# A change to a kernel

A Trainium2 kernel in raw Bass. Each change is traced through the code before it is run; then its result is given, and at the end why.

## The inputs

From the reference program:

~~~python
D_MODEL = 1024
BATCH = 1
SEQ = 512
DEPTH = 1
HEAD_DIM = 64
NSA_HEADS = 8
NSA_KV_HEADS = 2
NSA_REP = NSA_HEADS // NSA_KV_HEADS
CMP_LEN = 32
CMP_STRIDE = 16
CMP_HID = 256
SEL_LEN = 64
SEL_TOPN = 16
WINDOW = 512
SEL_FORCE = 1e4
MLA_HEADS = 8
Q_LORA = 256
KV_LORA = 128
QK_NOPE = 64
QK_ROPE = 32
V_DIM = 64
ROPE_THETA = 10000.0
N_BUCKETS = 32
MAX_DISTANCE = 2048
PEER_HEADS = 8
PEER_NKEYS = 128
PEER_EXPERTS = PEER_NKEYS * PEER_NKEYS
PEER_QDIM = 256
PEER_TOPK = 16
PEER_CHUNK = 128
Q_BLOCK = 128
EPS = 1e-6
NEG = -1e30
NSA_WIDTH = NSA_HEADS * HEAD_DIM
MLA_WIDTH = MLA_HEADS * V_DIM
KV_WIDTH = NSA_KV_HEADS * HEAD_DIM
IN_SIZES = (NSA_WIDTH,) + (KV_WIDTH,) * 6 + (3 * NSA_HEADS, Q_LORA, KV_LORA, QK_ROPE)
IN_TOTAL = NSA_WIDTH + 6 * KV_WIDTH + 3 * NSA_HEADS + Q_LORA + KV_LORA + QK_ROPE
kernel_name = "hymba_nsa_mla_peer_block"
_drawn_inputs = setup_inputs
def setup_inputs(seed: int = 0) -> dict:
    key = jax.random.key(seed)
    k = jax.random.split(key, 26)
    L = DEPTH
    def nrm(kk, shape, scale):
        return jax.random.normal(kk, shape, jnp.float32) * scale
    def gain(kk, shape):
        return 1.0 + 0.05 * jax.random.normal(kk, shape, jnp.float32)
    positions = (jnp.arange(SEQ, dtype=jnp.int32)[None, :]
                 + jax.random.randint(k[1], (BATCH, 1), 0, 4096, dtype=jnp.int32))
    return {
        "x": nrm(k[0], (BATCH, SEQ, D_MODEL), 1.0),
        "positions": positions,
        "norm1_g": gain(k[2], (L, D_MODEL)),
        "w_in": nrm(k[3], (L, D_MODEL, IN_TOTAL), D_MODEL ** -0.5),
        "cmp_pos": nrm(k[4], (L, CMP_LEN, HEAD_DIM), 0.1),
        "cmp_k_w1": nrm(k[5], (L, CMP_LEN * HEAD_DIM, CMP_HID), (CMP_LEN * HEAD_DIM) ** -0.5),
        "cmp_k_w2": nrm(k[6], (L, CMP_HID, HEAD_DIM), CMP_HID ** -0.5),
        "cmp_v_w1": nrm(k[7], (L, CMP_LEN * HEAD_DIM, CMP_HID), (CMP_LEN * HEAD_DIM) ** -0.5),
        "cmp_v_w2": nrm(k[8], (L, CMP_HID, HEAD_DIM), CMP_HID ** -0.5),
        "t5_bias": nrm(k[9], (N_BUCKETS, NSA_HEADS), 0.5),
        "q_norm_g": gain(k[10], (L, Q_LORA)),
        "w_q_up": nrm(k[11], (L, Q_LORA, MLA_HEADS * (QK_NOPE + QK_ROPE)), Q_LORA ** -0.5),
        "kv_norm_g": gain(k[12], (L, KV_LORA)),
        "w_kv_up": nrm(k[13], (L, KV_LORA, MLA_HEADS * (QK_NOPE + V_DIM)), KV_LORA ** -0.5),
        "grp_norm_nsa": gain(k[14], (L, NSA_WIDTH)),
        "grp_norm_mla": gain(k[15], (L, MLA_WIDTH)),
        "w_out": nrm(k[16], (L, NSA_WIDTH + MLA_WIDTH, D_MODEL), (NSA_WIDTH + MLA_WIDTH) ** -0.5),
        "norm2_g": gain(k[17], (L, D_MODEL)),
        "peer_wq": nrm(k[18], (L, D_MODEL, PEER_HEADS * PEER_QDIM), D_MODEL ** -0.5),
        "peer_keys1": nrm(k[19], (L, PEER_NKEYS, PEER_QDIM // 2), (PEER_QDIM // 2) ** -0.5),
        "peer_keys2": nrm(k[20], (L, PEER_NKEYS, PEER_QDIM // 2), (PEER_QDIM // 2) ** -0.5),
        "peer_u": nrm(k[21], (L, PEER_EXPERTS, D_MODEL), D_MODEL ** -0.5),
        "peer_v": nrm(k[22], (L, PEER_EXPERTS, D_MODEL), PEER_HEADS ** -0.5),
        "final_g": gain(k[23], (D_MODEL,)),
    }
def setup_inputs(seed=0):
    import zlib
    import numpy as np
    out = dict(_drawn_inputs(seed))
    spreads = {}
    factors = {}
    for name, (base, spread) in spreads.items():
        noise = np.random.default_rng([zlib.crc32(name.encode()), seed]).standard_normal(out[name].shape)
        drawn = base * np.exp(spread * noise) if base else spread * noise
        out[name] = jnp.asarray(drawn.astype(out[name].dtype))
    for name, factor in factors.items():
        out[name] = (out[name] * factor).astype(out[name].dtype)
    return out
~~~

## The kernel

This version passes the check below. Parts that the changes do not touch are left out, as marked.

~~~python
from contextlib import ExitStack
import numpy as np
import concourse.bass as bass
from concourse import mybir
F32 = mybir.dt.float32
F32R = mybir.dt.float32r
BF16 = mybir.dt.bfloat16
I32 = mybir.dt.int32
U32 = mybir.dt.uint32
ALU = mybir.AluOpType
ACT = mybir.ActivationFunctionType
X = mybir.AxisListType.X
P = 128
D = 1024
S = 512
QT = S // P
KD = D // P
DH = 64
# ... lines 19 to 33 left out
R_CQ, R_CKV, R_VS, R_VW, R_KR, R_G = 0, 256, 384, 512, 640, 672
# ... lines 35 to 39 left out
NKEYS = 128
TOPK = 16
PH = 8
GT = QT - 1
DT = GT * P
SLOTS = PH * TOPK
# ... lines 46 to 52 left out
class Region:
    def __init__(self, nc, start, end):
        self.nc, self.at, self.end = nc, start, end
    def take(self, name, shape, dt=F32):
        size = int(np.prod(shape[1:])) * (2 if dt == BF16 else 4)
        tensor = self.nc.alloc_sbuf_tensor_at(name, shape, dt, offset=self.at)
        self.at += (size + 31) // 32 * 32
        assert self.at <= self.end, (name, self.at, self.end)
        return tensor
# ... lines 62 to 69 left out
def project(nc, io, m, psum):
    with ExitStack() as ctx:
        sb = m.scratch().take
        m.spent = []
        def sem(name):
            m.spent.append(ctx.enter_context(nc.semaphore(name)))
            return m.spent[-1]
# ... lines 77 to 190 left out
        def _(act):
# ... lines 192 to 196 left out
            def split(i):
                w = ROW_W if i < C0 else D
                act.wait_ge(w_in[i % 2], 16 * (i // 2 + 1))
                if i >= 2:
                    act.wait_ge(tile_mm, i - 1)
                act.activation(w_hi[:, i % 2, 0:w], w_raw[:, i % 2, 0:w], ACT.Copy).then_inc(whi_ok, 1)
# ... lines 203 to 277 left out
        def _(dve):
# ... lines 279 to 283 left out
            def split(i):
                w = ROW_W if i < C0 else D
                dve.wait_ge(whi_ok, i + 1)
                dve.tensor_tensor(w_lo[:, i % 2, 0:w], w_raw[:, i % 2, 0:w], w_hi[:, i % 2, 0:w].bitcast(F32),
                                  ALU.subtract).then_inc(wlo_ok, 1)
            dve.memset(t5x[BUCKETS:BUCKETS + 1, :], NEG).then_inc(neg_ok, 1)
            for t in range(QT):
# ... lines 291 to 295 left out
                dve.tensor_scalar(stat[:, 1, t:t + 1], stat[:, 0, t:t + 1], 1.0 / D, EPS, ALU.mult, ALU.add).then_inc(x_var, 1)
# ... lines 297 to 300 left out
                dve.tensor_scalar(scale[:, t, :], m.eye[:, :], stat[:, 3, t:t + 1], None, ALU.mult).then_inc(x_dg, 1)
# ... lines 302 to 304 left out
            for k in range(KD):
                dve.wait_ge(hhi_ok, k + 1)
                dve.scalar_tensor_tensor(out=h_lo[:, k, :], in0=psum[:, k, :], scalar=g1[:, k:k + 1],
                                         in1=h_hi[:, k, :].bitcast(F32), op0=ALU.mult, op1=ALU.subtract).then_inc(h_ok, 1)
# ... lines 309 to 314 left out
            def angles():
# ... lines 316 to 320 left out
                dve.tensor_scalar(turns[:, 0, :], a, 1 / (2 * np.pi), None, ALU.mult).then_inc(step, 1)
# ... lines 322 to 332 left out
            def norms():
# ... lines 334 to 336 left out
                for t in range(QT):
                    dve.tensor_scalar(lat[:, t, 0:256], m.rows[:, t, R_CQ:R_CKV], m.lstat[:, 2, t:t + 1], None, ALU.mult)
                    dve.tensor_scalar(lat[:, t, 256:384], m.rows[:, t, R_CKV:R_VS], m.lstat[:, 2, QT + t:QT + t + 1],
                                      None, ALU.mult).then_inc(lat_ok, 1)
            def rotate_keys():
# ... lines 342 to 344 left out
                for n, (xx, tt) in enumerate(((k1, cos), (k2, sin), (k1, sin), (k2, cos))):
                    dve.tensor_tensor(kpart[:, n], xx, tt, ALU.mult).then_inc(step, 1)
# ... lines 347 to 350 left out
            def rotate_queries(t):
# ... lines 352 to 355 left out
                for n, (xx, tt) in enumerate(((q1, cos_t), (q2, sin_t), (q1, sin_t), (q2, cos_t))):
                    dve.tensor_tensor(part[:, n, t], xx, tt, ALU.mult).then_inc(step, 1)
# ... lines 358 to 362 left out
            def blocks():
                dve.wait_ge(pair_ok, 128)
                for c in range(2):
                    for g in range(GROUPS):
                        raw = pairs[:, c, g, :]
                        raw = bass.AP(tensor=raw.tensor, offset=raw.offset,
# ... lines 369 to 371 left out
            for j in range(N_COLS):
                if j % 2 == 1:
# ... lines 374 to 377 left out
                    else:
                        dve.tensor_scalar(m.qT[:, j - C_Q, :], psum[:, j, :], NSA_SCALE, None, ALU.mult).then_inc(cols_v, 1)
# ... lines 380 to 431 left out
        def _(pe):
# ... lines 433 to 447 left out
            for k in range(KD):
                pe.wait_ge(wlo_ok, k + 1)
                for t in range(QT):
                    ts = slice(t * P, (t + 1) * P)
                    for b, (lo, hi) in enumerate(((0, S), (S, ROW_W))):
                        for n, (h, w) in enumerate(((h_hi, w_hi), (h_hi, w_lo), (h_lo, w_hi))):
                            mm = pe.matmul(psum[:, 2 * t + b, 0:hi - lo], h[:, k, ts], w[:, k % 2, lo:hi],
                                           start=(k == 0 and n == 0), stop=(k == KD - 1 and n == 2),
                                           skip_group_check=True)
# ... lines 457 to 459 left out
            for j in range(N_COLS):
# ... lines 461 to 464 left out
                hi = w_hi[:, i % 2, :].rearrange("p (k n) -> p k n", k=KD)
                lo = w_lo[:, i % 2, :].rearrange("p (k n) -> p k n", k=KD)
                product3(pe, psum[:, j, :], hi, lo, h_hi, h_lo).then_inc(tile_mm, 1)
# ... lines 468 to 537 left out
def attend(nc, io, m, psum):
# ... lines 539 to 548 left out
    with ExitStack() as ctx:
        sb = m.scratch().take
        def sem(name):
            return ctx.enter_context(nc.semaphore(name))
# ... lines 553 to 564 left out
        t_mm, t_v, t_a, v_mm = sem("t_mm"), sem("t_v"), sem("t_a"), sem("v_mm")
# ... lines 566 to 581 left out
        def copy_out(eng, u):
            i, b, g = units[u]
            eng.wait_ge(t_mm, u + 1)
# ... lines 585 to 596 left out
            else:
                nc.scalar.activation(dst, src, ACT.Copy).then_inc(t_a, 1)
# ... lines 599 to 605 left out
        def _(pe):
# ... lines 607 to 624 left out
            def turn(u):
# ... lines 626 to 636 left out
                mm.then_inc(t_mm, 1)
            def values(u):
# ... lines 639 to 654 left out
                for n in range(i + 1):
                    for k, h in enumerate(heads):
                        if b < 3:
                            lo = (R_VS, R_VW)[b - 1] + h // half * DH
# ... lines 659 to 675 left out
        def _(act):
            for s in range(n_units + DRAIN + 1):
                if s < n_units:
                    i, b, h = units[s]
                    act.wait_ge(s_in, s + 1)
                    if s >= RING:
                        act.wait_ge(t_mm, s - RING + 1)
# ... lines 683 to 690 left out
                if s > DRAIN and s - DRAIN - 1 in finish:
# ... lines 692 to 697 left out
                    act.activation(m.o_hi[:, 4 * c:4 * c + 4, i * P:(i + 1) * P],
                                   og[:, o % 2, :].rearrange("p (k n) -> p k n", k=4), ACT.Copy).then_inc(ohi_ok, 1)
# ... lines 700 to 716 left out
        def _(dve):
# ... lines 718 to 722 left out
            def factor(u):
                i, b, h = units[u]
                dve.wait_ge(e_ok, u + 1)
                gate = m.gate[:, i, :].rearrange("p (h b) -> p b h", b=3)
# ... lines 727 to 735 left out
                if u >= RING:
                    dve.wait_ge(t_mm, u - RING + 1)
# ... lines 738 to 741 left out
            dve.tensor_scalar(gate0, gate0, m.seen[:, 0:1], None, ALU.mult).then_inc(seen_ok, 1)
            dve.wait_ge(seen_ok, 1)
            for s in range(n_units + DRAIN + 1):
                if s < n_units:
# ... lines 746 to 751 left out
                    if b == 0:
# ... lines 753 to 758 left out
                        dve.tensor_tensor(out, out, top[:, s, :].unsqueeze(2).to_broadcast([P, 4, N_CMP]),
                                          ALU.subtract).then_inc(s_in, 1)
# ... lines 761 to 782 left out
def output(nc, io, m, psum):
    with ExitStack() as ctx:
        sb = m.scratch().take
        def sem(name):
            return ctx.enter_context(nc.semaphore(name))
# ... lines 788 to 799 left out
        y_sq, y_var, y_std, y_rs, y_dg, yT_mm, hi_ok, lo_ok = (
            sem("y_sq"), sem("y_var"), sem("y_std"), sem("y_rs"), sem("y_dg"), sem("yT_mm"), sem("hi_ok"), sem("lo_ok"))
# ... lines 802 to 804 left out
        def _(sp):
# ... lines 806 to 812 left out
            for t in range(QT):
                sp.wait_ge(y_ok, 2 * QT + 2 * t + 2)
                sp.dma_start(io.x2.rearrange("(t p) d -> t p d", p=P)[t], m.x[:, t, :]).then_inc(x2_out, 16)
# ... lines 816 to 820 left out
        def _(act):
            def split(k):
                act.wait_ge(m.wo_in[k % 2], 16 * (k // 2 + 1))
                act.activation(w_hi[:, k, :], m.wo_raw[:, k % 2, :], ACT.Copy).then_inc(wh_ok, 1)
# ... lines 825 to 837 left out
            for c in range(2):
                act.wait_ge(m.wq_in[c], 16)
                act.activation(m.wq_hi[:, c].rearrange("p k n -> p (k n)"), m.wq_raw[:, c].rearrange("p k n -> p (k n)"),
                               ACT.Copy).then_inc(m.wqhi_ok, 1)
            for k in range(KD):
                act.wait_ge(yT_mm, k + 1)
                act.activation(m.h_hi[:, k, :], psum[:, k, :], ACT.Copy, scale=m.gain[:, 1, k:k + 1]).then_inc(hi_ok, 1)
        @block.vector
        def _(dve):
            def split(k):
                dve.wait_ge(wh_ok, k + 1)
                dve.tensor_tensor(w_lo[:, k, :], m.wo_raw[:, k % 2, :], w_hi[:, k, :].bitcast(F32), ALU.subtract
                                  ).then_inc(wl_ok, 1)
            split(0)
            dve.wait_ge(g_mm, 1)
            dve.tensor_scalar(stat[:, 1, :], psum[:, 7, 0:2 * QT], 1.0 / NSA_W, EPS, ALU.mult, ALU.add).then_inc(g_var, 1)
# ... lines 854 to 859 left out
            for c in range(2):
                for j, (t, b) in enumerate(banks):
# ... lines 862 to 865 left out
                    dve.scalar_tensor_tensor(out=xs, in0=psum[:, j, :], scalar=stat[:, 3, 2 * t + c:2 * t + c + 1],
                                             in1=xs, op0=ALU.mult, op1=ALU.add).then_inc(y_ok, 1)
# ... lines 868 to 877 left out
            dve.scalar_tensor_tensor(out=m.h_tok[:, :], in0=m.x[:, GT, :], scalar=stat2[:, 3, GT:GT + 1],
                                     in1=g2_row[:, :], op0=ALU.mult, op1=ALU.mult).then_inc(m.htok_ok, 1)
# ... lines 880 to 884 left out
            for k in range(KD):
                dve.wait_ge(hi_ok, k + 1)
                dve.scalar_tensor_tensor(out=m.h_lo[:, k, :], in0=psum[:, k, :], scalar=m.gain[:, 1, k:k + 1],
                                         in1=m.h_hi[:, k, :].bitcast(F32), op0=ALU.mult, op1=ALU.subtract
                                         ).then_inc(lo_ok, 1)
        @block.tensor
        def _(pe):
            def product(j, k, start, stop):
                t, b = banks[j]
                ts, bs = slice(t * P, (t + 1) * P), slice(b * S, (b + 1) * S)
                for n, (o, w) in enumerate(((m.o_hi, w_hi), (m.o_hi, w_lo), (m.o_lo, w_hi))):
                    mm = pe.matmul(psum[:, j, :], o[:, k, ts], w[:, k, bs],
                                   start=(start and n == 0), stop=(stop and n == 2), skip_group_check=True)
                return mm
# ... lines 899 to 932 left out
def peer_score(m, t, h, c):
    part, at = {GT: (m.ps_early, 0), 0: (m.ps_early, 1), 1: (m.ps_late, 0), 2: (m.ps_late, 1)}[t]
# ... lines 935 to 985 left out
def peer_scores(nc, io, m, psum):
    with ExitStack() as ctx:
        def sem(name):
            return ctx.enter_context(nc.semaphore(name))
        raw, keys = m.wq_raw, m.keys
        hi = m.wq_hi
        lo = m.wq_lo
        qp = m.qp
        keys_in, raw_in = m.keys_in, m.wq_in
        hi_ok, lo_ok = m.wqhi_ok, m.wqlo_ok
# ... lines 996 to 1005 left out
        def _(sp):
            for c in range(2):
                sp.dma_start(m.u_raw[:, c], io.uT[c]).then_inc(m.u_in[c], 16)
            with sp.Fori(1, rounds) as h:
                for c in range(2):
                    sp.wait_ge(lo_ok, 2 * h - 1 + c)
# ... lines 1012 to 1014 left out
        def _(act):
            def split(h, c):
                act.wait_ge(raw_in[c], 16 * h + 16)
                act.activation(hi[:, c].rearrange("p k n -> p (k n)"), raw[:, c].rearrange("p k n -> p (k n)"),
                               ACT.Copy).then_inc(hi_ok, 1)
            def queries(h, c):
                act.wait_ge(q_mm, 2 * h + 1 + c)
                act.activation(qp[:, c, :], psum[:, c, :], ACT.Copy).then_inc(q_ok, 1)
# ... lines 1023 to 1029 left out
        def _(dve):
            def split(h, c):
                dve.wait_ge(hi_ok, 2 * h + 1 + c)
                dve.tensor_tensor(lo[:, c].rearrange("p k n -> p (k n)"), raw[:, c].rearrange("p k n -> p (k n)"),
                                  hi[:, c].rearrange("p k n -> p (k n)").bitcast(F32), ALU.subtract).then_inc(lo_ok, 1)
# ... lines 1035 to 1051 left out
        def _(pe):
            def turn(h, first):
                for c in range(2):
                    pe.wait_ge(lo_ok, 2 * h + 1 + c)
                    if not first:
                        pe.wait_ge(q_ok, 2 * h - 1 + c)
                    product3(pe, psum[:, c, :], hi[:, c], lo[:, c], m.h_hi, m.h_lo).then_inc(q_mm, 1)
# ... lines 1059 to 1070 left out
N_TILES = NKEYS
ROUNDS = N_TILES // 2
QUAD = 4
CHUNK = P
CHUNKS = DT // CHUNK
QUADS = CHUNK // QUAD
U_BUFS = 4
U_RING = 7
V_RING = 5
ORDER = (0, 2, 1)
WHOLE = 56
PART = 32
# ... lines 1083 to 1089 stand in the diff
def quad_tile(q):
    if q < SPARSER:
        return FIRST_QUAD + q * (DENSER - FIRST_QUAD) // SPARSER
    return DENSER + (q - SPARSER) // 2
TURN_AT = tuple(quad_tile(ch * QUADS) - 1 for ch in range(CHUNKS))
DOTS_AT = ((TURN_AT[0], EARLY_DOTS), (WHOLE, 78), (ROUTED_AT[1], 82), (DENSER, SLOTS))
# ... lines 1096 to 1099 left out
def quads_of(i):
    return [q for q in range(CHUNKS * QUADS) if quad_tile(q) == i]
# ... lines 1102 to 1108 left out
def gates_of(io, first, count):
# ... lines 1110 to 1116 left out
def experts(nc, io, m, psum):
    with ExitStack() as ctx:
        sb = m.scratch().take
        def sem(name):
            return ctx.enter_context(nc.semaphore(name))
        hi = sb("u_hi", [P, 2, KD, P], F32R)
        lo = sb("u_lo", [P, 2, KD, P], F32R)
        act_out = sb("act_out", [P, 2, DT])
        raw_in = m.u_in + [sem("u_in2"), sem("u_in3")]
        hi_ok, a_mm, a_ok = sem("uhi_ok"), sem("a_mm"), sem("a_ok")
        lo_ok = sem("ulo_ok")
        a_out, w_out = m.a_out, m.w_out
        r_step, routed_ok, g_exp, g_norm, slot_mm, slots_ok = (
            sem("r_step"), sem("routed_ok"), sem("g_exp"), sem("g_norm"), sem("slot_mm"), sem("slots_ok"))
        hot_ok, is1_ok, w_mm, w_ok = sem("hot_ok"), sem("is1_ok"), sem("w_mm"), sem("w_ok")
        iota_ok = sem("iota_ok")
        eid_ok, dot_ok, sact_ok, coef_ok = sem("eid_ok"), sem("dot_ok"), sem("sact_ok"), sem("coef_ok")
        ug_in = [sem(f"ug_in{k}") for k in range(U_RING)]
        block = ctx.enter_context(nc.Block())
        own = slice(SLOTS, 2 * SLOTS)
        def raw(i):
# ... lines 1138 to 1140 left out
        def _(sp):
            def load(i):
# ... lines 1143 to 1145 left out
                elif j is not None:
                    sp.wait_ge(lo_ok, j - WHOLE + 1)
                sp.dma_start(raw(i), io.uT[i]).then_inc(raw_in[u_buf(i)], 16)
            def store(i):
                sp.wait_ge(a_ok, i + 1)
                sp.dma_start(io.acts[i], act_out[:, i % 2, :]).then_inc(a_out[i % 2], 16)
            load(2)
            for i in range(N_TILES):
                if i + 3 < N_TILES:
                    load(i + 3)
                if i == N_TILES - 2:
                    for c in range(2):
                        sp.wait_ge(lo_ok, N_TILES - 6 + c - WHOLE + 1)
                        sp.dma_start(m.v_first[:, c, :, DT:S],
                                     io.v[c * P:(c + 1) * P, :].rearrange("p (k n) -> p k n", k=KD)
                                     ).then_inc(m.v_in[c], 16)
                        sp.wait_ge(a_out[c], 16)
                        sp.wait_ge(dot_ok, SLOTS)
                        sp.dma_start(m.acts_in[:, c, :], io.acts[c]).then_inc(m.a_in[c], 16)
                    for part in range(PARTS):
# ... lines 1166 to 1171 stand in the diff
                      allow_small_or_imprecise_dtypes=True).then_inc(iota_ok, 1)
            pool.iota(m.iota_pairs[:, :, :], pattern=[[2, NKEYS // 2], [1, 2]], base=0, channel_multiplier=0,
                      allow_small_or_imprecise_dtypes=True).then_inc(iota_ok, 1)
            pool.wait_ge(eid_ok, 1)
            for s in range(SLOTS):
                k = s % U_RING
                if s >= U_RING:
                    pool.wait_ge(dot_ok, s - U_RING + 1)
# ... lines 1180 to 1183 left out
        def _(act):
            def split(i):
                act.wait_ge(raw_in[u_buf(i)], 16 * u_loads(i))
                act.activation(hi[:, i % 2], raw(i), ACT.Copy).then_inc(hi_ok, 1)
            def gelu(i):
                c = i % 2
                if i >= 2:
                    act.wait_ge(a_out[c], 16 * (i // 2))
                act.activation(act_out[:, c, :], psum[:, c, 0:DT], ACT.Gelu).then_inc(a_ok, 1)
            def soften(n, first, count):
                act.wait_ge(routed_ok, n)
                cols = slice(first * SLOTS, (first + count) * SLOTS)
                act.activation(m.routed[:, 2, cols], m.routed[:, 2, cols], ACT.Exp).then_inc(g_exp, 1)
            def evict(q):
                ch, n = divmod(q, QUADS)
                act.wait_ge(w_mm, q + 1)
                part, j = divmod(n, PART_QUADS)
                if ch == 1 and j == 0:
                    act.wait_ge(w_out[part], 16)
                if ch == 2 and n == 2 * PART_QUADS:
                    act.wait_ge(dot_ok, SLOTS)
# ... lines 1205 to 1213 stand in the diff
                if i + 3 in TURN_AT[1:]:
                    soften(2 + TURN_AT.index(i + 3), 1, 1)
                for q in quads_of(i):
                    evict(q)
                    if q < QUADS and (q + 1) % PART_QUADS == 0:
# ... lines 1219 to 1226 stand in the diff
            link = chain.link
            def pick(part):
                cpos = m.cpos[:, :, :].rearrange("p h k -> p (h k)")
                cols = slice(part * SLOTS, (part + 1) * SLOTS)
                row, col = m.rcf[:, 0, :], m.rcf[:, 1, :]
                over, first, far, near = (m.decode[:, n, :] for n in range(4))
                dve.tensor_scalar(m.rc[:, 0, :], cpos, 3, None, ALU.logical_shift_right)
                dve.tensor_copy(m.wheref[:, :, :, :], m.where[:, :, :, :].rearrange("p c h k -> p c (h k)").unsqueeze(3
                                ).to_broadcast([P, 2, SLOTS, 2]))
                link(dve.tensor_scalar(m.rc[:, 1, :], cpos, 7, None, ALU.bitwise_and))
                link(dve.tensor_copy(m.rcf[:, :, :], m.rc[:, :, :]))
                dve.tensor_scalar(first, row, 1.0, 8.0, ALU.is_equal, ALU.mult)
                dve.tensor_scalar(far, row, -1.0, 0.0, ALU.add, ALU.max)
                link(dve.scalar_tensor_tensor(out=near, in0=row, scalar=8.0, in1=col, op0=ALU.mult, op1=ALU.add))
                link(dve.tensor_scalar(over, near, -float(WIDE_TO), 0.0, ALU.add, ALU.max))
                dve.tensor_tensor(m.rcb[:, 0, :], far, over, ALU.add)
                link(dve.tensor_tensor(near, col, over, ALU.subtract))
                link(dve.tensor_tensor(m.rcb[:, 1, :], near, first, ALU.add))
# ... lines 1245 to 1258 left out
                dve.tensor_tensor(m.routed[:, 2, cols].rearrange("p (h k) -> p h k", h=PH), m.ctop[:, :, :],
                                  m.ctop[:, :, 0:1].to_broadcast([P, PH, TOPK]), ALU.subtract).then_inc(routed_ok, 1)
# ... lines 1261 to 1266 left out
            def gate_rows(ch):
                dve.wait_ge(g_exp, ch + 1)
                normalise(1, m.routed[:, 2, own]).then_inc(g_norm, 1)
                if ch == 0:
                    link(normalise(0, m.sgate[:, :]))
            def slots(ch):
                dve.wait_ge(slot_mm, ch + 1)
                if ch:
                    dve.wait_ge(hot_ok, ch * QUADS)
# ... lines 1276 to 1289 left out
            def dot(s):
                k = s % U_RING
                dve.wait_ge(ug_in[k], 16 * (s // U_RING) + 16)
                dve.tensor_tensor_reduce(m.u_rows[:, k, :], m.u_rows[:, k, :], m.h_tok[:, :], 1.0, 0.0,
                                         ALU.mult, ALU.add, m.sdot[:, s:s + 1]).then_inc(dot_ok, 1)
            def rest(i):
                dve.wait_ge(hi_ok, i - WHOLE + 1)
                if i == WHOLE:
                    dve.wait_ge(a_mm, WHOLE)
                dve.tensor_tensor(lo[:, i % 2], raw(i), hi[:, i % 2].bitcast(F32), ALU.subtract).then_inc(lo_ok, 1)
# ... lines 1300 to 1330 left out
            for i in range(TURN_AT[0] - 1, N_TILES):
                if i >= WHOLE:
# ... lines 1333 to 1335 left out
                if i in TURN_AT:
                    slots(TURN_AT.index(i))
# ... lines 1338 to 1342 left out
                            pick(1)
                if i == TURN_AT[1] + 1:
                    pick(1)
                while i >= TURN_AT[0] and s < due(DOTS_AT, i):
                    dot(s)
                    s += 1
# ... lines 1349 to 1354 stand in the diff
        @block.tensor
        def _(pe):
            def tile(i):
                c = i % 2
                if i < WHOLE:
                    pe.wait_ge(raw_in[u_buf(i)], 16 * u_loads(i))
                else:
                    pe.wait_ge(lo_ok, i - WHOLE + 1)
                if i >= 2:
                    pe.wait_ge(a_ok, i - 1)
                if i < WHOLE:
                    for k in range(KD):
                        mm = pe.matmul(psum[:, c, 0:DT], raw(i)[:, k, :], m.h_raw[:, k, :], start=(k == 0), stop=(k == KD - 1))
                else:
                    mm = product3(pe, psum[:, c, 0:DT], hi[:, c], lo[:, c], m.h_hi[:, :, 0:DT], m.h_lo[:, :, 0:DT])
                mm.then_inc(a_mm, 1)
            def turn(ch):
# ... lines 1372 to 1374 left out
                for n in range(3):
                    mm = pe.transpose(psum[:, 4, n * P:(n + 1) * P], m.routed[:, n, own], m.eye[:, :])
                mm.then_inc(slot_mm, 1)
            def gates(q):
                if q >= 2:
                    pe.wait_ge(w_ok, q - 1)
# ... lines 1381 to 1386 left out
            pe.wait_ge(m.hraw_ok, 1)
            for i in range(N_TILES):
                if i in TURN_AT:
                    turn(TURN_AT.index(i))
                tile(i)
# ... lines 1392 to 1397 stand in the diff
    first = max(GROUP * g - 2, 0)
    return first, min(GROUP * g + 2, N_TILES) - first
def combine(nc, io, m, psum):
    with ExitStack() as ctx:
# ... lines 1402 to 1415 stand in the diff
        fg = early.take("final_gain", [P, D])
        gates = Region(nc, shared, early.at).take("gates", [P, 2, PARTS, GROUP, PART])
        v_rows = [early.take(f"v_rows{k}", [P, D]) for k in range(3)]
        v_rows += [sb(f"v_rows{k}", [P, D]) for k in range(3, V_RING)]
# ... lines 1420 to 1428 stand in the diff
            sem("tile_mm"), sem("f_add"), sem("f_sq"), sem("f_var"), sem("f_std"), sem("f_rs"), sem("f_ok"), sem("f_out"))
        rest_in, fg_in = sem("rest_in"), sem("fg_in")
        block = ctx.enter_context(nc.Block())
        order = [GT] + list(range(GT))
        x2_dram = io.x2.rearrange("(t p) d -> p t d", p=P)
        @block.sync
# ... lines 1435 to 1442 stand in the diff
                first, count = group_tiles(g)
                if g >= 3:
                    sp.wait_ge(wa_ok, sum(group_tiles(g - 2)))
                sp.dma_start(gates[:, g % 2, :, 0:count, :], gates_of(io, first, count)).then_inc(g_in[g % 2], 16)
            for c in range(2):
                sp.wait_ge(vlo_ok[c], 1)
            load_gates(1)
            sp.dma_start(x2[:, GT, :], x2_dram[:, GT, :]).then_inc(x2_in, 16)
            for c in range(2):
                sp.wait_ge(m.a_out[c], 16 * ROUNDS)
            for j in range(2, N_TILES):
# ... lines 1454 to 1461 stand in the diff
                sp.wait_ge(f_ok, i + 1)
                sp.dma_start(io.out.rearrange("(t p) d -> t p d", p=P)[t], x2[:, t, :]).then_inc(f_out, 16)
            sp.wait_ge(f_out, 16 * QT)
        @block.gpsimd
        def _(pool):
            def gather(s):
                k = s % V_RING
                if s >= V_RING:
                    pool.wait_ge(acc_ok, s - V_RING + 1)
# ... lines 1471 to 1473 left out
            for c in range(2):
                pool.wait_ge(vlo_ok[c], 1)
                pool.wait_ge(m.a_out[c], 16 * ROUNDS)
            for s in range(SLOTS):
                gather(s)
        @block.scalar
        def _(act):
            def split(r, c, first=False):
                act.wait_ge(v_in[c], 16 * r + 16)
                if first:
                    act.activation(hi[:, c, :].rearrange("p (k n) -> p k n", k=KD), m.v_first[:, c, :, DT:S],
                                   ACT.Copy).then_inc(vhi_ok, 1)
                else:
                    act.wait_ge(o_mm, 2 * r - 1 + c)
# ... lines 1488 to 1494 stand in the diff
                    split(r, c)
            for i, t in enumerate(order):
                act.wait_ge(f_add, i + 1)
                if i:
                    act.wait_ge(f_sq, i)
                else:
                    act.wait_ge(vlo_ok[0], ROUNDS)
                act.activation(junk, x2[:, t, :], ACT.Square, accum_out=stat[:, 0, t:t + 1]).then_inc(f_sq, 1)
                act.wait_ge(f_var, i + 1)
# ... lines 1504 to 1510 stand in the diff
                dve.wait_ge(g_in[g % 2], 16 * (g // 2) + 16)
                gate = m.gates_in[:, :, j, :] if g == 0 else gates[:, g % 2, :, j - group_tiles(g)[0], :]
# ... lines 1513 to 1523 stand in the diff
                                  hi[:, c, :].bitcast(F32).rearrange("p (k n) -> p k n", k=KD), ALU.subtract
                                  ).then_inc(vlo_ok[c], 1)
                dve.wait_ge(wahi_ok, j + 1)
                dve.tensor_tensor(wa_lo[:, c, :], wa[:, c, :], wa_hi[:, c, :].bitcast(F32), ALU.subtract
                                  ).then_inc(walo_ok, 1)
            def accumulate(s):
                k = s % V_RING
                dve.wait_ge(vg_in[k], 16 * (s // V_RING) + 16)
                if s:
                    dve.wait_ge(acc_ok, s)
                else:
# ... lines 1535 to 1546 stand in the diff
                xt = x2[:, t, :].rearrange("p (b n) -> p b n", b=2)
                dve.tensor_tensor(xt, psum[:, 2 * t:2 * t + 2, :], xt, ALU.add).then_inc(f_add, 1)
            for i, t in enumerate(order):
                if i + 1 < QT:
                    add(order[i + 1])
                dve.wait_ge(f_sq, i + 1)
                dve.tensor_scalar(stat[:, 1, t:t + 1], stat[:, 0, t:t + 1], 1.0 / D, EPS, ALU.mult, ALU.add
                                  ).then_inc(f_var, 1)
                dve.wait_ge(f_std, i + 1)
                dve.reciprocal(stat[:, 3, t:t + 1], stat[:, 2, t:t + 1]).then_inc(f_rs, 1)
                dve.wait_ge(f_rs, i + 1)
                dve.scalar_tensor_tensor(out=x2[:, t, :], in0=x2[:, t, :], scalar=stat[:, 3, t:t + 1], in1=fg[:, :],
# ... lines 1559 to 1585 stand in the diff
    base = (nc.sbuf_base + 63) // 64 * 64
    end = nc.sbuf_usable_end
    shared = base + 1 * KB + 64
    late = shared + 32 * KB
    rows = late + 16 * KB
    rest = rows + 16 * KB
    top = Region(nc, base, shared)
    m.eye = top.take("eye", [P, P])
    m.sgate = top.take("sgate", [P, SLOTS])
    m.early = lambda: Region(nc, shared, late)
    m.late = lambda: Region(nc, late, rows)
    m.x = Region(nc, rows, rest).take("x_rows", [P, QT, D])
    kept = Region(nc, rest, end)
# ... lines 1599 to 1606 left out
    m.gate = kept.take("gate", [P, QT, 3 * HEADS])
# ... lines 1608 to 1619 left out
    last = Region(nc, tail, end)
# ... lines 1621 to 1624 left out
    with ExitStack() as own:
        psum = own.enter_context(nc.psum_tensor("psum", [P, 8, S], F32))
        m.wq_in = [own.enter_context(nc.semaphore("wq_in0")), own.enter_context(nc.semaphore("wq_in1"))]
        m.u_in = [own.enter_context(nc.semaphore("u_in0")), own.enter_context(nc.semaphore("u_in1"))]
        m.keys_in = own.enter_context(nc.semaphore("keys_in"))
        m.gain_in = own.enter_context(nc.semaphore("gain_in"))
        m.wo_in = [own.enter_context(nc.semaphore("wo_in0")), own.enter_context(nc.semaphore("wo_in1"))]
        m.b_out, m.b_rep = own.enter_context(nc.semaphore("b_out")), own.enter_context(nc.semaphore("b_rep"))
        m.b_tile, m.pair_ok = own.enter_context(nc.semaphore("b_tile")), own.enter_context(nc.semaphore("pair_ok"))
        m.scratch = lambda: Region(nc, kept.at, end)
# ... lines 1635 to 1638 left out
        m.scratch = lambda: Region(nc, attend_free, tail)
# ... lines 1640 to 1644 left out
        m.v_first = m.early().take("v_first", [P, 2, KD, S])
        dense_at = late
        after = late + 2 * NKEYS * CHUNK * 4
        first = Region(nc, after, tail)
# ... lines 1649 to 1652 left out
        m.htok_ok = own.enter_context(nc.semaphore("htok_ok"))
        m.scratch = lambda: Region(nc, rest, after)
# ... lines 1655 to 1659 left out
        m.wqhi_ok = own.enter_context(nc.semaphore("wqhi_ok"))
        m.wqlo_ok = own.enter_context(nc.semaphore("wqlo_ok"))
        output(nc, io, m, psum)
        m.dense = Region(nc, dense_at, after).take("dense", [P, 2, PARTS, NKEYS, PART])
        before = Region(nc, dense_at, dense_at + 32 * KB)
# ... lines 1665 to 1686 left out
        u_at = end // 32 * 32 - 8 * KB
        act_bytes, h_bytes = 2 * DT * 4, KD * DT * 4
        m.u_raw = Region(nc, u_at, end).take("u_raw", [P, 2, KD, P])
        m.hraw_ok = own.enter_context(nc.semaphore("hraw_ok"))
        m.h_raw = Region(nc, u_at - act_bytes - h_bytes, u_at - act_bytes).take("h_raw", [P, KD, DT])
        assert first.at <= u_at - act_bytes - h_bytes
        peer_scores(nc, io, m, psum)
        slots = Region(nc, work, u_at)
        m.eid = slots.take("eid", [P, SLOTS], U32)
        m.sdot = slots.take("sdot", [P, SLOTS])
        m.sact = m.sdot
        m.coef = m.sdot
        kept_to = slots.at
        m.slot_key = slots.take("slot_key", [P, 2, CHUNK, 2], BF16)
        m.slot_gate = slots.take("slot_gate", [P, 3, CHUNK, 2], BF16)
        m.iota_pairs = slots.take("iota_pairs", [P, NKEYS // 2, 2], BF16)
        m.is1 = slots.take("is1", [P, 2, QUAD, NKEYS], BF16)
        m.hot2 = slots.take("hot2", [P, 2, QUAD, NKEYS], BF16)
        m.hot1 = slots.take("hot1", [P, 2, 3, QUAD, NKEYS], BF16)
        ahead = Region(nc, after, work)
        m.acts_in = ahead.take("acts_in", [P, 2, DT])
        m.gates_in = ahead.take("gates_in", [P, PARTS, 2, PART])
        m.a_out = [own.enter_context(nc.semaphore("a_out0")), own.enter_context(nc.semaphore("a_out1"))]
        m.w_out = [own.enter_context(nc.semaphore(f"w_out{part}")) for part in range(PARTS)]
# ... lines 1711 to 1720 stand in the diff
    d = np.maximum(dist, 1).astype(np.float32)
    exact = BUCKETS // 2
    large = exact + (np.log(d / exact) / np.float32(np.log(2048 / exact)) * (BUCKETS - exact)).astype(np.int32)
    bucket = np.where(dist < exact, np.maximum(dist, 0), np.minimum(large, BUCKETS - 1))
    bucket = np.where(dist < 0, BUCKETS, bucket)
    return (np.arange(BUCKETS + 1)[:, None] == bucket[None, :]).astype(np.float32)
def layout(inputs):
# ... lines 1728 to 1737 left out
    cuts = np.split(a["w_in"][0], np.cumsum(sizes)[:-1], axis=1)
# ... lines 1739 to 1770 left out
class Dram:
    def __init__(self, nc, arrays):
        def given(name):
            a = arrays[name]
            return nc.dram_tensor(name, a.shape, mybir.dt.from_np(a.dtype), kind="ExternalInput").ap()
        def scratch(name, shape):
# ... lines 1777 to 1803 left out
        self.x2 = scratch("x2", (S, D))
        self.acts = scratch("acts", (NKEYS, P, DT))
# ... lines 1806 to 1815 left out
~~~

## The check

Each version is built for the chip and then run in the instruction-level simulator with its race detector on. The run must end, and the outputs must be finite and agree with the reference within bounds. A version can fail by a data race, a semaphore race, a deadlock, NaN or inf, wrong values, a read of memory that it has not written, or a refusal by the build. The simulator fills memory that was never written with NaN and refuses most reads of bytes that still belong to an earlier tile.

## Change 1, to the kernel above

~~~diff
--- before.py
+++ after.py
@@ -1083,7 +1083,7 @@
 PARTS = CHUNK // PART
 PART_QUADS = PART // QUAD
 FIRST_QUAD = 17
-DENSER = 108
+DENSER = 106
 SPARSER = 56
 EARLY_DOTS = 6
 ROUTED_AT = (42, 67)
@@ -1166,6 +1166,11 @@
                         sp.wait_ge(w_out[part], 16)
                     sp.dma_start(m.gates_in[:, :, :, :], gates_of(io, 0, 2)).then_inc(m.g_in[0], 16)
                 store(i)
+            for c in range(2):
+                sp.wait_ge(lo_ok, N_TILES - 2 + c - WHOLE + 1)
+                sp.dma_start(m.v_raw[:, c, :], io.v[(2 + c) * P:(3 + c) * P, :]).then_inc(m.v_in[c], 16)
+            sp.wait_ge(m.wa_ok, 1)
+            sp.dma_start(m.acts_in[:, 0, :], io.acts[2]).then_inc(m.a_in[0], 16)
         @block.gpsimd
         def _(pool):
             pool.iota(m.iota[:, :, :], pattern=[[1, TOPK], [0, TOPK]], base=0, channel_multiplier=0,
@@ -1205,9 +1210,18 @@
                 act.activation(m.dense[:, chunk_at(ORDER[ch]), part, :, j * QUAD:(j + 1) * QUAD].rearrange("p a t -> p t a"),
                                psum[:, 2 + q % 2, :].rearrange("p (t a) -> p t a", t=QUAD), ACT.Copy).then_inc(w_ok, 1)
             for i in range(N_TILES):
+                if i == N_TILES - 1:
+                    act.wait_ge(m.wa_ok, 1)
+                    act.activation(m.wa_hi[:, 0, :], m.wa[:, 0, :], ACT.Copy).then_inc(m.wahi_ok, 1)
+                    act.wait_ge(dot_ok, SLOTS)
+                    act.activation(m.sact[:, :], m.sdot[:, :], ACT.Gelu).then_inc(sact_ok, 1)
                 act.wait_ge(a_mm, i + 1)
                 if WHOLE - 2 <= i < N_TILES - 2:
                     split(i + 2)
+                if i == N_TILES - 2:
+                    act.wait_ge(m.v_in[0], 16)
+                    act.activation(m.v_hi[:, 0, :].rearrange("p (k n) -> p k n", k=KD), m.v_first[:, 0, :, DT:S],
+                                   ACT.Copy).then_inc(m.vhi_ok, 1)
                 gelu(i)
                 if i == TURN_AT[0] - 3:
                     soften(2, 0, 2)
@@ -1219,8 +1233,6 @@
                         part = q // PART_QUADS
                         act.wait_ge(w_ok, q + 1)
                         act.dma_start(io.gates[part], m.dense[:, chunk_at(ORDER[0]), part]).then_inc(w_out[part], 16)
-            act.wait_ge(dot_ok, SLOTS)
-            act.activation(m.sact[:, :], m.sdot[:, :], ACT.Gelu).then_inc(sact_ok, 1)
         @block.vector
         def _(dve):
             chain = Chain(dve, r_step, m.pause)
@@ -1349,6 +1361,18 @@
                 if i + 1 in TURN_AT:
                     gate_rows(TURN_AT.index(i + 1))
             assert s == SLOTS and step == [PAIRS * ROUTE_STEPS] * 2
+            dve.wait_ge(m.vhi_ok, 1)
+            dve.tensor_tensor(m.v_lo[:, 0, :].rearrange("p (k n) -> p k n", k=KD), m.v_first[:, 0, :, DT:S],
+                              m.v_hi[:, 0, :].bitcast(F32).rearrange("p (k n) -> p k n", k=KD), ALU.subtract
+                              ).then_inc(m.vlo_ok[0], 1)
+            dve.wait_ge(w_ok, CHUNKS * QUADS)
+            dve.wait_ge(m.a_in[0], 16)
+            dve.wait_ge(m.g_in[0], 16)
+            weigh(dve, m, 0, m.gates_in[:, :, 0, :]).then_inc(m.wa_ok, 1)
+            dve.wait_ge(m.wahi_ok, 1)
+            dve.wait_ge(a_out[0], 16 * ROUNDS)
+            dve.tensor_tensor(m.wa_lo[:, 0, :], m.wa[:, 0, :], m.wa_hi[:, 0, :].bitcast(F32), ALU.subtract
+                              ).then_inc(m.walo_ok, 1)
             dve.wait_ge(sact_ok, 1)
             dve.tensor_tensor(m.coef[:, :], m.sact[:, :], m.sgate[:, :], ALU.mult).then_inc(coef_ok, 1)
             dve.wait_ge(coef_ok, 1)
@@ -1392,6 +1416,14 @@
                 for q in quads_of(i):
                     gates(q)
 GROUP = 4
+X2_AT = (N_TILES // 4, N_TILES // 2, 3 * N_TILES // 4)
+def weigh(dve, m, j, gate):
+    c = j % 2
+    dve.tensor_tensor(m.wa[:, c, 0:CHUNK].rearrange("p (q t) -> p q t", t=PART),
+                      m.acts_in[:, c, 0:CHUNK].rearrange("p (q t) -> p q t", t=PART), gate, ALU.mult)
+    return dve.tensor_tensor(m.wa[:, c, CHUNK:DT].rearrange("p (o q t) -> p o q t", o=2, t=PART),
+                             m.acts_in[:, c, CHUNK:DT].rearrange("p (o q t) -> p o q t", o=2, t=PART),
+                             m.dense[:, :, :, j, :], ALU.mult)
 def group_of(j):
     return (j + 2) // GROUP
 def group_tiles(g):
@@ -1402,14 +1434,10 @@
         sb = m.scratch().take
         def sem(name):
             return ctx.enter_context(nc.semaphore(name))
-        hi = sb("v_hi", [P, 2, D], F32R)
-        lo = sb("v_lo", [P, 2, D], F32R)
+        hi, lo, raw = m.v_hi, m.v_lo, m.v_raw
         acts = m.acts_in
-        wa = sb("wa", [P, 2, DT])
-        wa_hi = sb("wa_hi", [P, 2, DT], F32R)
-        wa_lo = sb("wa_lo", [P, 2, DT], F32R)
+        wa, wa_hi, wa_lo = m.wa, m.wa_hi, m.wa_lo
         stat = sb("fstat", [P, 4, QT])
-        raw = sb("v_raw", [P, 2, D])
         early = m.early()
         x2 = early.take("x2_back", [P, QT, D])
         shared = early.at
@@ -1420,9 +1448,8 @@
         junk = raw[:, 0, :]
         v_in, x2_in = m.v_in, sem("x2_in")
         a_in, g_in = m.a_in, m.g_in
-        vhi_ok, wa_ok, wahi_ok, walo_ok, o_mm = (
-            sem("vhi_ok"), sem("wa_ok"), sem("wahi_ok"), sem("walo_ok"), sem("o2_mm"))
-        vlo_ok = [sem("vlo_ok0"), sem("vlo_ok1")]
+        vhi_ok, wa_ok, wahi_ok, walo_ok, vlo_ok = m.vhi_ok, m.wa_ok, m.wahi_ok, m.walo_ok, m.vlo_ok
+        o_mm = sem("o2_mm")
         vg_in = [sem(f"vg_in{k}") for k in range(V_RING)]
         acc_ok = sem("acc_ok")
         t_mm, f_add, f_sq, f_var, f_std, f_rs, f_ok, f_out = (
@@ -1435,8 +1462,11 @@
         def _(sp):
             def load(j):
                 c = j % 2
-                sp.wait_ge(vlo_ok[c], j // 2)
-                sp.dma_start(raw[:, c, :], io.v[j * P:(j + 1) * P, :]).then_inc(v_in[c], 16)
+                if j >= 4:
+                    sp.wait_ge(vlo_ok[c], j // 2)
+                    sp.dma_start(raw[:, c, :], io.v[j * P:(j + 1) * P, :]).then_inc(v_in[c], 16)
+                if j == 2:
+                    return
                 sp.wait_ge(wa_ok, j - 1)
                 sp.dma_start(acts[:, c, :], io.acts[j]).then_inc(a_in[c], 16)
             def load_gates(g):
@@ -1454,8 +1484,9 @@
                 load(j)
                 if j % GROUP == 0:
                     load_gates(j // GROUP + 1)
-                if j == N_TILES // 2:
-                    sp.dma_start(x2[:, 0:GT, :], x2_dram[:, 0:GT, :]).then_inc(rest_in, 16)
+                if j in X2_AT:
+                    t = X2_AT.index(j)
+                    sp.dma_start(x2[:, t, :], x2_dram[:, t, :]).then_inc(rest_in, 16)
             sp.wait_ge(wa_ok, N_TILES)
             sp.dma_start(fg[:, :], io.final_g.partition_broadcast(P)).then_inc(fg_in, 16)
             for i, t in enumerate(order):
@@ -1488,7 +1519,6 @@
                     act.activation(hi[:, c, :], raw[:, c, :], ACT.Copy).then_inc(vhi_ok, 1)
                 act.wait_ge(wa_ok, 2 * r + 1 + c)
                 act.activation(wa_hi[:, c, :], wa[:, c, :], ACT.Copy).then_inc(wahi_ok, 1)
-            split(0, 0, True)
             split(0, 1, True)
             with act.Fori(1, ROUNDS) as r:
                 for c in range(2):
@@ -1504,7 +1534,7 @@
                 act.activation(stat[:, 2, t:t + 1], stat[:, 1, t:t + 1], ACT.Sqrt).then_inc(f_std, 1)
         @block.vector
         def _(dve):
-            def weigh(j):
+            def ready(j):
                 c = j % 2
                 g = group_of(j)
                 dve.wait_ge(a_in[c], 16 * (j // 2) + 16)
@@ -1513,11 +1543,7 @@
                 if j >= 2:
                     dve.wait_ge(walo_ok, j - 1)
                     dve.wait_ge(wahi_ok, j - 1)
-                dve.tensor_tensor(wa[:, c, 0:CHUNK].rearrange("p (q t) -> p q t", t=PART),
-                                  acts[:, c, 0:CHUNK].rearrange("p (q t) -> p q t", t=PART), gate, ALU.mult)
-                dve.tensor_tensor(wa[:, c, CHUNK:DT].rearrange("p (o q t) -> p o q t", o=2, t=PART),
-                                  acts[:, c, CHUNK:DT].rearrange("p (o q t) -> p o q t", o=2, t=PART),
-                                  m.dense[:, :, :, j, :], ALU.mult).then_inc(wa_ok, 1)
+                weigh(dve, m, j, gate).then_inc(wa_ok, 1)
                 dve.wait_ge(vhi_ok, j + 1)
                 src = m.v_first[:, c, :, DT:S] if j < 2 else raw[:, c, :].rearrange("p (k n) -> p k n", k=KD)
                 dve.tensor_tensor(lo[:, c, :].rearrange("p (k n) -> p k n", k=KD), src,
@@ -1535,12 +1561,11 @@
                     dve.wait_ge(x2_in, 16)
                 return dve.scalar_tensor_tensor(out=x2[:, GT, :], in0=v_rows[k][:, :], scalar=m.coef[:, s:s + 1],
                                                 in1=x2[:, GT, :], op0=ALU.mult, op1=ALU.add)
-            for j in range(N_TILES):
-                weigh(j)
-                if j:
-                    accumulate(j - 1).then_inc(acc_ok, 1)
+            for j in range(1, N_TILES):
+                ready(j)
+                accumulate(j - 1).then_inc(acc_ok, 1)
             accumulate(SLOTS - 1).then_inc(f_add, 1)
-            dve.wait_ge(rest_in, 16)
+            dve.wait_ge(rest_in, 16 * GT)
             dve.wait_ge(fg_in, 16)
             def add(t):
                 dve.wait_ge(t_mm, t + 1)
@@ -1559,27 +1584,35 @@
                                          op0=ALU.mult, op1=ALU.mult).then_inc(f_ok, 1)
         @block.tensor
         def _(pe):
-            def tile(r, c, first=False, last=False):
+            def product(c, t, first=False, last=False):
+                ts = slice(t * P, (t + 1) * P)
+                for b in range(2):
+                    bs = slice(b * S, (b + 1) * S)
+                    for n, (w, v) in enumerate(((wa_hi, hi), (wa_hi, lo), (wa_lo, hi))):
+                        mm = pe.matmul(psum[:, 2 * t + b, :], w[:, c, ts], v[:, c, bs],
+                                       start=(first and n == 0), stop=(last and n == 2), skip_group_check=True)
+                return mm
+            def given(r, c):
                 pe.wait_ge(vlo_ok[c], r + 1)
                 pe.wait_ge(walo_ok, 2 * r + 1 + c)
+            def tile(r, c, first=False):
+                given(r, c)
                 for t in range(GT):
-                    ts = slice(t * P, (t + 1) * P)
-                    for b in range(2):
-                        bs = slice(b * S, (b + 1) * S)
-                        for n, (w, v) in enumerate(((wa_hi, hi), (wa_hi, lo), (wa_lo, hi))):
-                            mm = pe.matmul(psum[:, 2 * t + b, :], w[:, c, ts], v[:, c, bs],
-                                           start=(first and n == 0), stop=(last and n == 2), skip_group_check=True)
-                    if last:
-                        mm.then_inc(t_mm, 1)
-                if not last:
-                    mm.then_inc(o_mm, 1)
+                    mm = product(c, t, first)
+                mm.then_inc(o_mm, 1)
             tile(0, 0, first=True)
             tile(0, 1)
             with pe.Fori(1, ROUNDS - 1) as r:
                 for c in range(2):
                     tile(r, c)
-            tile(ROUNDS - 1, 0)
-            tile(ROUNDS - 1, 1, last=True)
+            given(ROUNDS - 1, 0)
+            product(0, 0)
+            product(0, 1)
+            given(ROUNDS - 1, 1)
+            product(1, 0, last=True).then_inc(t_mm, 1)
+            product(0, 2)
+            product(1, 1, last=True).then_inc(t_mm, 1)
+            product(1, 2, last=True).then_inc(t_mm, 1)
 def hymba_peer_layer(nc, io):
     KB = 1024
     m = Memory()
@@ -1711,10 +1744,22 @@
         m.a_in = [own.enter_context(nc.semaphore("a_in0")), own.enter_context(nc.semaphore("a_in1"))]
         m.g_in = [own.enter_context(nc.semaphore("g_in0")), own.enter_context(nc.semaphore("g_in1"))]
         m.v_in = [own.enter_context(nc.semaphore("v_in0")), own.enter_context(nc.semaphore("v_in1"))]
-        assert slots.at <= u_at - act_bytes - 16 * KB
-        m.scratch = lambda: Region(nc, u_at - act_bytes - 16 * KB, u_at)
+        split_at = u_at - act_bytes - 16 * KB
+        assert slots.at <= split_at
+        split = Region(nc, split_at, u_at - act_bytes)
+        m.v_hi = split.take("v_hi", [P, 2, D], F32R)
+        m.v_lo = split.take("v_lo", [P, 2, D], F32R)
+        m.v_raw = Region(nc, u_at, end).take("v_raw", [P, 2, D])
+        weighed = Region(nc, kept_to, split_at)
+        m.wa = weighed.take("wa", [P, 2, DT])
+        m.wa_hi = weighed.take("wa_hi", [P, 2, DT], F32R)
+        m.wa_lo = Region(nc, u_at - act_bytes, u_at).take("wa_lo", [P, 2, DT], F32R)
+        m.vhi_ok, m.wa_ok = own.enter_context(nc.semaphore("vhi_ok")), own.enter_context(nc.semaphore("wa_ok"))
+        m.wahi_ok, m.walo_ok = own.enter_context(nc.semaphore("wahi_ok")), own.enter_context(nc.semaphore("walo_ok"))
+        m.vlo_ok = [own.enter_context(nc.semaphore("vlo_ok0")), own.enter_context(nc.semaphore("vlo_ok1"))]
+        m.scratch = lambda: Region(nc, split_at, u_at)
         experts(nc, io, m, psum)
-        m.scratch = lambda: Region(nc, kept_to, end)
+        m.scratch = lambda: Region(nc, weighed.at, split_at)
         combine(nc, io, m, psum)
 def bucket_onehot():
     dist = S - 1 - np.arange(BIAS_L)
~~~

### Trace

1. Hunks in order.
 - `DENSER` 108→106 moves `quad_tile`, `TURN_AT` and `DOTS_AT`.
 - SP in `experts` gains two `v_raw` loads (`v_in[c]`) and the load of `acts[2]` (`a_in[0]`).
 - ACT gains `wa_hi[:,0]`, an earlier `sact`, and `v_hi[:,0]`.
 - DVE gains `v_lo[:,0]`, `weigh` 0 and `wa_lo[:,0]`.
 - `weigh` becomes a function and `X2_AT` is new.
 - `combine` takes its buffers and semaphores from `m`. `load` skips the V loads for j<4 and the acts load for j=2. `x2` comes back in three loads. `split(0,0)` and weigh 0 go.
 - PE reorders the last round.
 - The layout places `v_hi`, `v_lo`, `v_raw`, `wa`, `wa_hi`, `wa_lo`.

2. Quads. The last q is 95, so 106 + (95-56)//2 = 125. All evictions are then issued before ACT reaches i=126. DVE's `w_ok >= CHUNKS*QUADS` (96) does not depend on ACT at i=127. `due` is unseen, but `assert s == SLOTS` stays.

3. Space, in bytes. `wa`+`wa_hi` take 6144, `fstat` 64, two `v_rows` 8192: 14400 from `kept_to` to `split_at`. The old layout took 16384+9216+64+8192+8192 = 42048 from `kept_to` to `end`. From `split_at` to `end` is 19456+8192 = 27648 plus under 32. The gap is therefore at least 14400 after rounding to 32. The region fits.

4. Overlays. `v_hi` lies on `u_hi`, `v_lo` on `u_lo`, `v_raw` on `u_raw`, and `wa_lo` (3072 bytes at `u_at - act_bytes`) on `act_out`. `wa` and `wa_hi` lie on `slot_key`, `slot_gate`, `iota_pairs`, `is1` and part of `hot2`. PE's reads of the hot buffers are over once `w_ok` is 96.

5. Is `v_hi[:,0]` written while tile 126 reads `u_hi[:,0]`? ACT at i=126 has passed `act.wait_ge(a_mm, i + 1)`, which is 127, so tile 126 is done; tile 127 reads half 1. `v_lo[:,0]` follows `vhi_ok >= 1`. Both are ordered.

6. Is there a cycle at i=127? ACT waits for `wa_ok >= 1`. DVE needs `vhi_ok` (ACT, i=126), `w_ok` 96, and `a_in[0]` and `g_in[0]` (SP, i=126, before `store(126)`). SP needs `dot_ok` from DVE's loop, which ends before these waits. DVE's later `a_out[0] >= 1024` needs store 126, whose gelu ACT issues at i=126. No cycle appears.

7. `v_in[0]`. The first DMA fills `v_first[:,0]`. ACT waits for 16 at i=126, before `gelu(126)`. SP's `store(126)` waits for `a_ok >= 127`, then comes the second DMA on `v_in[0]`. The second load starts only after the wait was met. Likewise `a_in[0]`: its second DMA follows `m.wa_ok >= 1`, after DVE's wait for 16.

8. `v_in[1]`. SP at i=126 issues the `v_first[:,1,:,DT:S]` load with `.then_inc(m.v_in[c], 16)`. After `store(127)` it runs `sp.wait_ge(lo_ok, N_TILES - 2 + c - WHOLE + 1)`, 72 for c=1, and issues `v_raw[:,1]` with the same increment. What says the first load has landed? The only wait on its value 16 is `act.wait_ge(v_in[c], 16 * r + 16)` in `split(0, 1, True)`, in the next block. SP's intervening waits are `a_out[1] >= 16`, `dot_ok`, `w_out`, `a_ok` and `lo_ok`; none descends from `v_in[1]`. Two DMAs can thus be in flight on one semaphore, and the wait for 16 can be filled by a mix of their increments. The Trainium skill's DMA page states this case: partial completions of the later DMA can fill the count, and issue on one queue gives no completion order. The old code loaded j=3 only after `vlo_ok[1] >= 1`, which followed that wait. The new code loses that order.

9. `v_raw` bytes. `lo_ok` 71 and 72 mean the splits of tiles 126 and 127 are done. The placement by `u_buf` is left out, so which tile sits in which half cannot be checked.

10. `wa_lo[:,0]` on `act_out[:,0]`: DVE runs `dve.wait_ge(a_out[0], 16 * ROUNDS)`, 1024, covering store 126. `wa_lo[:,1]` lies on `act_out[:,1]`, which store 127 reads. DVE writes it in `ready(1)`, having waited for `a_in[1] >= 16`, `g_in[0]`, `vhi_ok >= 2` and `wahi_ok >= 2`. ACT's `split(0,1,True)` waits only for `v_in[1]` and `wa_ok >= 2`. The waits for `a_out[1]` at 1024 stand on SP and Pool, and neither feeds `ready(1)`; `accumulate(0)`, which descends from Pool's, comes after. The store's read of `act_out[:,1]` and DVE's write are unordered, a second fault. A block end, as far as printed, does not wait for this DMA.

11. The rest of `combine`. j=2: `load(2)` returns early, and DVE's `a_in[0] >= 32` is met by the prefetch. j=4: the V load waits for `vlo_ok[0] >= 2`. j=127 follows `vlo_ok[1] >= 63` and `wa_ok >= 126`. `rest_in` reaches 48 from three DMAs and is waited for only at its total, `16 * GT`. `v_rows` and `x2` on `v_first` still follow `vlo_ok[c] >= 1` for both halves.

12. PE's last round. Each bank pair 2t, 2t+1 receives c=0 before c=1: `product(0,0)`, `product(0,1)`, `product(1,0)`, `product(0,2)`, `product(1,1)`, `product(1,2)`. `t_mm` rises to 1, 2, 3 for t = 0, 1, 2, as `add` expects. While DVE adds banks 0 and 1, PE works in 4, 5, 2 and 3. No bank is shared.

13. Weighing. Two orderings are missing, both on the odd half: the shared `v_in[1]` and the `act_out[:,1]` reuse. ACT's wait on `v_in[1]` comes first in `combine`, before `wahi_ok` reaches 2 and before DVE's write of `wa_lo[:,1]`. A semaphore race is the forecast, with the data race on `wa_lo[:,1]` close behind, should increments from one queue be accepted as ordered.

Verdict before the run: it fails with a semaphore race (chance of passing: 7 in 100).

### Result

The version failed with a data race.

~~~text
RaceCondition: Single-core race (core 0)
WRITE(wa_lo_5325) without proper synchronization with prior op READ(act_out_5328) that updates a_out1 to 1024, but this WRITE only waited on a_out1 >= 1008. The prior op is SDMA packets on HWDGE queue of SP (qSPDynamicHW) engines 0,1,2,3,4,5,6,7,8,9,10,11,12,13,14,15 (#323 on engine 0).
Prior Instruction I-5852 :  SP DMACopy wait:S[a_ok]>=128 out=[dt.float32@acts_set+6242304:[[384, 128], [1, 384]]] in=[dt.float32@act_out_5328_set+384:[[768, 128], [1, 384]]] queue=qSPDynamicHW mode=Copy oob_is_err=True cce_op=AluOpType.bypass single_packet=False ant_dge_precooked=True  update:S[a_out1]+=16
Current Instruction I-14061 : DVE TensorTensor wait:S[wahi_ok]>=2 out=[dt.float32r@wa_lo_5325_set+384:[[768, 128], [1, 384]]] in=[dt.float32@wa_5323_set+384:[[768, 128], [1, 384]], dt.float32@wa_hi_5324_set+384:[[768, 128], [1, 384]]] op=AluOpType.subtract  update:S[walo_ok]++1
~~~

## Trying a fix

Step 10 found this fault: I-5852 is `store(127)`, reading `act_out[:,1]`; I-14061 is `ready(1)` writing `wa_lo[:,1]`, with `a_out1` proven to 1008, not 1024. DVE must wait for 1024 at the write. Step 8's overlap on `v_in[1]` needs SP to await 16 before reloading.

~~~diff
--- before.py
+++ after.py
@@ -1169,4 +1169,5 @@
             for c in range(2):
                 sp.wait_ge(lo_ok, N_TILES - 2 + c - WHOLE + 1)
+                sp.wait_ge(m.v_in[c], 16)
                 sp.dma_start(m.v_raw[:, c, :], io.v[(2 + c) * P:(3 + c) * P, :]).then_inc(m.v_in[c], 16)
             sp.wait_ge(m.wa_ok, 1)
@@ -1551,4 +1552,6 @@
                                   ).then_inc(vlo_ok[c], 1)
                 dve.wait_ge(wahi_ok, j + 1)
+                if j == 1:
+                    dve.wait_ge(m.a_out[1], 16 * ROUNDS)
                 dve.tensor_tensor(wa_lo[:, c, :], wa[:, c, :], wa_hi[:, c, :].bitcast(F32), ALU.subtract
                                   ).then_inc(walo_ok, 1)
~~~

`a_out[1]` reaches 1024 only when all 64 odd stores have landed, so the write of `wa_lo[:,1]` follows the last read. The second load on each `v_in` now follows the first load's full 16. Both awaited sets of DMAs are already issued and depend on neither new wait, so no cycle appears, and no byte moves. The remaining risk is a later overlay or a fault in the reordered last round, which the failed run may not have reached. Chance of passing: 84 in 100.

The patched version passed the check.

The run confirms that the patched version passes; it was not run on a chip. The wait on `m.a_out[1]` cures the reported race. "Step 8's overlap on `v_in[1]` needs SP to await 16" is not borne out: step 8's overlap likely does not exist, and for c=0 the order was already there.

## Why change 1 failed

The rule comes from the message and the code: an engine's write over a DMA's source must come after the transfer is known to be over, here by a wait for that DMA's completion count, made by the writing engine or by an engine whose later signal it waits for. Before change 1 placement protected the write: `wa_lo` ended 25600 bytes past `kept_to`, below `act_out`, which starts at least 30784 bytes past it.

A chip would be exposed too. By the Trainium skill's DMA page only the full count shows that the transfer is over, so `io.acts[127]` could receive `wa_lo` values. How often is not run.

The trace in hindsight. Step 10 found the reported race, but step 13 ranked it second to step 8. Step 8 held that none of SP's waits "descends from `v_in[1]`" and stopped at the names of the semaphores. `store(127)` waits for `a_ok` >= 128, and `gelu(127)` comes after `act.wait_ge(m.wa_ok, 1)`, which DVE raises only after `dve.wait_ge(m.g_in[0], 16)`. SP issued that gates load after the `v_first` load of half 1. The Trainium skill says a semaphore increment lands only after every earlier write from its SDMA engine, across queues. If both loads use all 16 engines (likely; the shape of `gates_of` is left out), `v_in[1]` stands at 16 before the `v_raw[:, 1]` load is issued, and the two loads are not mixed. The patched version adds a wait there, so its pass does not decide the point.

To carry over. When a buffer is moved onto one that a DMA still reads, check that each half's first write comes after that half's last transfer is known to be over, for example by a wait for that half's final completion count, on the writing engine or through a chain of waits that reaches it. Before calling two DMAs on one semaphore concurrent, trace the second one's waits back through the other engines.
